# A change to a kernel

A Trainium2 kernel in raw Bass. Each change is traced through the code before it is run; then its result is given, and at the end why.

## The inputs

From the reference program:

~~~python
D_MODEL = 1024
BATCH = 1
SEQ = 256
DEPTH = 2
DEC_BATCH = 8
DEC_SEQ = 8
PAST_LEN = 2048
PAGE_SIZE = 128
D_MIX = 2 * D_MODEL
HG_WIDTH = D_MIX // 2
HG_KDIM = 128
HG_HEADS = HG_WIDTH // HG_KDIM
HG_VDIM = HG_WIDTH // HG_HEADS
HG_CHUNK = 32
LB_FLOOR = 1e-30
M_DINNER = D_MIX - HG_WIDTH
M_HEADDIM = 64
M_HEADS = M_DINNER // M_HEADDIM
M_DSTATE = 128
M_GROUPS = 2
CONV_W = 4
CONV_DIM = M_DINNER + 2 * M_GROUPS * M_DSTATE
M_CHUNK = 64
DT_MIN = 0.001
DT_MAX = 0.1
D_FF = 2816
EPS = 1e-6
PROJ_SIZES = (HG_HEADS * HG_KDIM, HG_HEADS * HG_KDIM, HG_HEADS * HG_VDIM, HG_HEADS * HG_VDIM, M_DINNER, CONV_DIM, M_HEADS)
D_PROJ = sum(PROJ_SIZES)
PROJ_SPLITS = tuple(int(s) for s in np.cumsum(PROJ_SIZES)[:-1])
kernel_name = "hymba_hgrn2_mamba2_macaron_step"
_drawn_inputs = setup_inputs
def setup_inputs(seed: int = 0) -> dict:
    key = jax.random.key(seed)
    ks = jax.random.split(key, 24)
    f32 = jnp.float32
    def nrm(k, shape, fan):
        return jax.random.normal(k, shape, f32) * (fan ** -0.5)
    def gauss(k, shape, s=1.0):
        return jax.random.normal(k, shape, f32) * s
    dt = jnp.exp(jax.random.uniform(ks[9], (DEPTH, M_HEADS), f32) * (math.log(DT_MAX) - math.log(DT_MIN)) + math.log(DT_MIN))
    return {
        "x_prompt": gauss(ks[0], (BATCH, SEQ, D_MODEL)),
        "x_sample": gauss(ks[1], (DEC_BATCH, DEC_SEQ, D_MODEL)),
        "state_hgrn": gauss(ks[2], (DEPTH, DEC_BATCH, HG_HEADS, HG_KDIM, HG_VDIM), 0.5),
        "state_ssm": gauss(ks[3], (DEPTH, DEC_BATCH, M_HEADS, M_HEADDIM, M_DSTATE), 0.5),
        "state_conv": gauss(ks[4], (DEPTH, DEC_BATCH, CONV_W - 1, CONV_DIM)),
        "w_in": nrm(ks[5], (DEPTH, D_MODEL, D_PROJ), D_MODEL),
        "hg_lb_logits": gauss(ks[6], (DEPTH, HG_HEADS * HG_KDIM)),
        "conv_w": nrm(ks[7], (DEPTH, CONV_W, CONV_DIM), CONV_W),
        "conv_b": gauss(ks[8], (DEPTH, CONV_DIM), 0.02),
        "dt_bias": dt + jnp.log(-jnp.expm1(-dt)),
        "a_log": jnp.log(jax.random.uniform(ks[10], (DEPTH, M_HEADS), f32, minval=1.0, maxval=16.0)),
        "d_skip": 1.0 + gauss(ks[11], (DEPTH, M_HEADS), 0.1),
        "hg_norm_w": 1.0 + gauss(ks[12], (DEPTH, HG_WIDTH), 0.05),
        "ssm_norm_w": 1.0 + gauss(ks[13], (DEPTH, M_DINNER), 0.05),
        "w_out": nrm(ks[14], (DEPTH, D_MIX, D_MODEL), D_MIX),
        "ffn1_w_gate": nrm(ks[15], (DEPTH, D_MODEL, D_FF), D_MODEL),
        "ffn1_w_up": nrm(ks[16], (DEPTH, D_MODEL, D_FF), D_MODEL),
        "ffn1_w_down": nrm(ks[17], (DEPTH, D_FF, D_MODEL), D_FF),
        "ffn2_w_gate": nrm(ks[18], (DEPTH, D_MODEL, D_FF), D_MODEL),
        "ffn2_w_up": nrm(ks[19], (DEPTH, D_MODEL, D_FF), D_MODEL),
        "ffn2_w_down": nrm(ks[20], (DEPTH, D_FF, D_MODEL), D_FF),
        "norm_gain": 1.0 + gauss(ks[21], (DEPTH, 6, D_MODEL), 0.05),
    }
def setup_inputs(seed=0):
    import zlib
    import numpy as np
    out = dict(_drawn_inputs(seed))
    spreads = {}
    factors = {}
    for name, (base, spread) in spreads.items():
        noise = np.random.default_rng([zlib.crc32(name.encode()), seed]).standard_normal(out[name].shape)
        drawn = base * np.exp(spread * noise) if base else spread * noise
        out[name] = __import__('jax').numpy.asarray(drawn.astype(out[name].dtype))
    for name, factor in factors.items():
        out[name] = (out[name] * factor).astype(out[name].dtype)
    return out
~~~

## The kernel

This version passes the check below. Parts that the changes do not touch are left out, as marked.

~~~python
from contextlib import ExitStack
import concourse.bass as bass
from concourse import mybir
F32 = mybir.dt.float32
F32R = mybir.dt.float32r
I32 = mybir.dt.int32
U8 = mybir.dt.uint8
ACT = mybir.ActivationFunctionType
ALU = mybir.AluOpType
ds = bass.ds
P = 128
LAYERS = 2
D = 1024
DT_ = D // P
# ... lines 15 to 17 left out
T = SEQ + NS
# ... lines 19 to 23 left out
MH, HD = 16, 64
PAIRS = MH // 2
CT = 12
# ... lines 27 to 51 left out
C_GAIN, C_HGN, C_SSN, C_CB, C_CW, C_LBF, C_OML, C_DSK, C_DTB, C_A, C_END = (
# ... lines 53 to 58 left out
ENTRY, END = (7, 0, 1, 2, 3, 4, 5, 6), tuple(range(DT_))
SPLIT_AT = (0, 8, 12)
HALF_T = T // 2
ROWS = ((slice(0, 128), slice(0, 2)), (slice(0, 64), slice(2, 3)))
class Signal:
    def __init__(self, ctx, nc, name, per_layer, before=0):
        self.sem = ctx.enter_context(nc.semaphore(name))
        self.per_layer, self.before = per_layer, before
    def after(self, l, n):
        return l * self.per_layer + (n + self.before)
# ... lines 69 to 71 left out
def build(nc, a, o, ctx):
    base = (nc.sbuf_base + 31) // 32 * 32
    top = nc.sbuf_usable_end
    def place(name, shape, dtype, at):
        size = 4 if dtype in (F32, F32R, I32) else 1
        n = size
        for s in shape[1:]:
            n *= s
        assert at + n <= top, (name, at + n, top)
        return nc.alloc_sbuf_tensor_at(name, shape, dtype, offset=at), (at + n + 31) // 32 * 32
    at = base
    X, at = place("X", [P, DT_, T], F32, at)
    at_xh = at
    XH, at = place("XH", [P, DT_, T], F32R, at)
    at_xl = at
    XL, at = place("XL", [P, DT_, T], F32R, at)
    at_hh = at
    HH, at = place("HH", [P, FT, T], F32R, at)
    at_hl = at
    HL, at = place("HL", [P, FT, T], F32R, at)
    RAW, at = place("RAW", [P, 2, UNIT], F32, at)
    WH, at = place("WH", [P, 2, UNIT], F32R, at)
    WL, at = place("WL", [P, 2, UNIT], F32R, at)
    IDENT, at = place("IDENT", [P, P], F32, at)
    ONES, at = place("ONES", [P, P], F32, at)
    TRI, at = place("TRI", [P, P], F32, at)
    USTR, at = place("USTR", [P, P], F32, at)
    TRI8, at = place("TRI8", [NS, NS], F32, at)
    USTR8, at = place("USTR8", [NS, NS], F32, at)
    TRI8P, at = place("TRI8P", [NS, P], F32, at)
    MASKC, at = place("MASKC", [P, TREE_END, 32], U8, at)
    BLK4, at = place("BLK4", [NS, NB // 2], F32, at)
    SEL, at = place("SEL", [P, HG, P], F32, at)
    PALL, at = place("PALL", [P, LAYERS, C_END], F32, at)
    PAR, at = place("PAR", [P, C_END], F32, at)
    EPST, at = place("EPST", [P, 1], F32, at)
# ... lines 108 to 118 stand in the diff
    REM, at = place("REM", [P, 4, MH], F32, at)
    DREM, at = place("DREM", [P, 2, MH], F32, at)
    CUMS, at = place("CUMS", [P, 3, MH], F32, at)
    arena = at
    XROW, e = place("XROW", [P, 3, D], F32, arena)
    PROWA, ep = place("PROWA", [NROW_A, LAYERS, P], F32, at_hl)
    PROWB, ep = place("PROWB", [48, LAYERS, P], F32, ep)
    PROWC, ep = place("PROWC", [1, 3, LAYERS, MH], F32, ep)
# ... lines 127 to 136 left out
    MS, e = place("MS", [P, DT_, T], F32, arena)
    SQ, e = place("SQ", [P, DT_, T], F32, e)
# ... lines 139 to 222 left out
    PS = ctx.enter_context(nc.psum_tensor("PS", [P, 8, 512], F32))
# ... lines 224 to 227 left out
    def sig(name, per_layer=0, before=0):
        return Signal(ctx, nc, name, per_layer, before)
# ... lines 230 to 235 left out
    bank_free = sig("bank_free", 6)
# ... lines 237 to 246 left out
    bank_done = sig("bank_done", 3 * (DT_ - 1))
    postsq_ready = sig("postsq_ready", 3 * DT_)
    sqsum_ready = sig("sqsum_ready", 3 * (DT_ - 2))
# ... lines 250 to 252 left out
    scaled_ready = sig("scaled_ready", 24)
# ... lines 254 to 305 left out
    dsel_ready = sig("dsel_ready")
    ah_ready = sig("ah_ready", 8)
# ... lines 308 to 310 left out
    dtr_ready = sig("dtr_ready", 1)
    dturn_ready = sig("dturn_ready", 1)
    dt_step = sig("dt_step", 20)
# ... lines 314 to 320 stand in the diff
    pads_ready = sig("pads_ready", 3)
    xb_ready = sig("xb_ready", 12)
    z_ready = sig("z_ready", 4)
    acc_ready = sig("acc_ready", CT)
    tap_ready = sig("tap_ready", 3 * CT)
    xc_ready = sig("xc_ready", 6)
# ... lines 327 to 373 left out
    def unit(u0, i=None, step=2):
        if i is None:
            return u0 % 2, u0, u0 // 2
        return u0 % 2, i * step + u0, i * (step // 2) + u0 // 2
    @block.sync
    def _(sp):
# ... lines 380 to 392 left out
        def ffn(l, up, down, g, u_, d):
# ... lines 394 to 396 left out
            for j in range(5):
                fetch_rows(l, a[d], unit(down, j), j * 512)
                fetch_rows(l, a[d], unit(down + 1, j), j * 512 + 256)
            fetch_rows(l, a[d], unit(down + 10), 10 * 256)
# ... lines 401 to 412 left out
        for l in range(LAYERS):
# ... lines 414 to 443 left out
        for c in range(4):
            d = slice(2 * P * c, 2 * P * c + 2 * P)
# ... lines 446 to 450 left out
    def _(pool):
# ... lines 452 to 455 left out
        pool.wait_ge(const_step.sem, 8)
        nc.gpsimd.tensor_tensor(DSEL[:], IDENT[:, 0:MH], IDENT[:, 32:32 + MH], ALU.add).then_inc(dsel_ready.sem, 1)
# ... lines 458 to 463 stand in the diff
        def parted_queries(l, g):
            pool.wait_ge(w_ready.sem, w_ready.after(l, g * 16 + 16))
            nc.gpsimd.memset(QM[:], 0.0).then_inc(qm_ready.sem, 1)
            pool.wait_ge(qm_ready.sem, qm_ready.after(l, 3 * g + 1))
            for r in range(2):
                c = slice(SL * r, SL * r + SL)
# ... lines 470 to 472 left out
        def hgrn(l, g):
# ... lines 474 to 478 left out
            one = ONES[:, 0:1].rearrange("p (a b) -> p a b", a=1).broadcast_to([P, HG, T])
# ... lines 480 to 486 left out
            for h in range(HG):
# ... lines 488 to 492 left out
                nc.gpsimd.tensor_tensor(VM[:], *blocked(VTOK[0:NS, 2, h * KD:(h + 1) * KD], KD),
                                        ALU.mult).then_inc(vm_ready.sem, 1)
                if h == 0:
                    parted_queries(l, g)
                if g == 1 and h == 0:
                    nc.gpsimd.memset(XB[:, :, 0:CW - 1], 0.0).then_inc(zeros_ready.sem, 1)
                pool.wait_ge(qs_ready.sem, qs_ready.after(l, g * 4 + h + 1))
                s = HSIN[g][h % 3]
                nc.gpsimd.tensor_tensor(
                    s[:], s[:],
                    PROJ[g][0][:, h, SEQ + SL - 1:T:SL].rearrange("p (b o) -> p b o", o=1).broadcast_to([P, NB, KD]),
                    ALU.mult).then_inc(decayed.sem, 1)
        def blocked_keys(g):
            nc.gpsimd.tensor_tensor(
                BMK[:], BTOK[0:NS, 2, g * P:(g + 1) * P].rearrange("p (o v) -> p o v", o=1).broadcast_to([NS, NB // 2, P]),
                BLK4[:].rearrange("p (b o) -> p b o", o=1).broadcast_to([NS, NB // 2, P]), ALU.mult).then_inc(bmk_ready.sem, 1)
        def mamba(l):
            pool.wait_ge(xb_ready.sem, xb_ready.after(l, 12))
            pool.wait_ge(upd_ready.sem, upd_ready.after(l, 8))
            nc.gpsimd.tensor_tensor(CS[:, :, 0:3], XB[:, :, SEQ:PADP],
                                    ONES[:, 0:1].rearrange("p (a b) -> p a b", a=1).broadcast_to([P, CT, 3]),
# ... lines 514 to 522 left out
            for r in range(2):
                c = slice(SL * r, SL * r + SL)
# ... lines 525 to 533 left out
            for j, n in enumerate(TURNS[:2]):
# ... lines 535 to 539 left out
                nc.gpsimd.tensor_tensor(
                    WX[0:tn, n, :].rearrange("p (h d) -> p h d", d=HD),
                    DTX[0:tn, n, :].rearrange("p (h d) -> p h d", d=HD),
                    REM[0:tn, n, :].rearrange("p (h o) -> p h o", o=1).broadcast_to([tn, MH, HD]),
                    ALU.mult).then_inc(wx_ready.sem, 1)
            for i in range(PAIRS):
# ... lines 546 to 549 left out
                nc.gpsimd.tensor_tensor(
                    s[:], s[:],
                    DEC[:, i % 2].rearrange("p (b o) -> p b o", o=1).broadcast_to([P, NB, P]),
# ... lines 553 to 556 left out
        def ffn(l, f):
            def pair(j, par):
                pool.wait_ge(sg_ready.sem, sg_ready.after(l, j) + 1)
                nc.gpsimd.tensor_tensor(SR[:, par], SG[:, par],
                                        RINV[:].rearrange("p (o t) -> p o t", o=1).broadcast_to([P, 2, T]),
# ... lines 562 to 566 left out
        for l in range(LAYERS):
# ... lines 568 to 573 left out
    def _(act):
        def copy(out, in_, scale=1.0):
            return nc.scalar.activation(out, in_, ACT.Copy, scale=scale)
# ... lines 577 to 595 left out
        nc.scalar.preload_act_table_set("natural_log_exp_and_others")
# ... lines 597 to 609 left out
        def inverse_root(l, n, to, ps):
            act.wait_ge(stat_ready.sem, stat_ready.after(l, n))
            nc.scalar.activation(to, ps, ACT.Ln, bias=EPST[:], scale=1.0 / D).then_inc(root_ready.sem, 1)
            act.wait_ge(root_ready.sem, root_ready.after(l, n))
            nc.scalar.activation(RINV[:], RINV[:], ACT.Exp, scale=-0.5).then_inc(rinv_ready.sem, 1)
        def pre_norm(l, i):
# ... lines 616 to 626 left out
            if i == 1:
                split_hi(l, ahead(unit(U_IN)))
                for c in range(4):
# ... lines 630 to 636 stand in the diff
                else:
                    act.wait_ge(unit_done.sem, unit_done.after(l, last_unit + 1))
                nc.scalar.activation(SQ[:, m], PS[:, m, 0:T], ACT.Square).then_inc(postsq_ready.sem, 1)
            inverse_root(l, 2 * i + 2, RINV[:].rearrange("p (b t) -> p b t", b=2), PS[:, 0:2, T:T + HALF_T])
        def ffn(l, f, up, down):
# ... lines 642 to 657 left out
            act.wait_ge(h_ready.sem, h_ready.after(l, 11 * f + 11))
            copy(HH[:, 20:22, :], HF[:, 0]).then_inc(hh_ready.sem, 1)
# ... lines 660 to 665 stand in the diff
            elif l + 1 < LAYERS:
                split_hi(l + 1, unit(0))
# ... lines 668 to 673 left out
        def projected(l, g, c):
# ... lines 675 to 680 left out
            h = slice(2 * (c % 2), 2 * (c % 2) + 2)
            pre, kf, qf, vf, go = PROJ[g]
            if c < 2:
                if g == 0:
# ... lines 685 to 688 left out
                    h, ps = slice(0, HG), FS[:]
                nc.scalar.activation(pre[:, h], ps, ACT.Sigmoid).then_inc(fsig_ready.sem, 1)
                nc.scalar.activation(kf[:, h], ps, ACT.Sigmoid, scale=-1.0).then_inc(fsig_ready.sem, 1)
            elif c < 4:
# ... lines 693 to 695 left out
            elif c < 6:
# ... lines 697 to 713 left out
                act.wait_ge(vturn_ready.sem, vturn_ready.after(l, g * 3 + j + 1))
                copy(VTOK[0:tn, n, :], PS[0:tn, (4, 5, 2)[j], :]).then_inc(vtok_ready.sem, 1)
        def newest_tap(l, q):
            if q == 0:
                act.wait_ge(pads_ready.sem, pads_ready.after(l, 3))
                act.wait_ge(zeros_ready.sem, zeros_ready.after(l, 1))
            act.wait_ge(xb_ready.sem, xb_ready.after(l, 4 * q + 4))
            for c in range(4):
                k = 4 * q + c
                nc.scalar.activation(ACC[q][:, c, 0:CVW], XB[:, k, CW - 1:XBW], ACT.Identity, bias=col(C_CB + k),
                                     scale=col(C_CW + 3 * CT + k)).then_inc(acc_ready.sem, 1)
# ... lines 725 to 736 left out
        def tops(l, g):
            act.wait_ge(picked.sem, picked.after(l, (g + 1) * TREE_END))
            for j in range(4):
                p = slice(32 * j, 32 * j + 32)
                copy(APR[p, :, :, p].rearrange("p n h t -> p (n h) t"), APC[p, 0:2].rearrange("p n h t -> p (n h) t")).then_inc(apr_ready.sem, 1)
            for j in range(2):
                p = slice(32 * j, 32 * j + 32)
                copy(ASM[p, :, p], APC[p, 2]).then_inc(apr_ready.sem, 1)
            act.wait_ge(score_ready.sem, score_ready.after(l, g * 8 + 7))
            for j in (0, 2):
                p, c = slice(32 * j, 32 * j + 32), slice(32 * j + 32, 32 * j + 64)
# ... lines 748 to 752 left out
        def hgrn(l, g):
# ... lines 754 to 759 left out
            if g == 0:
                hgrn_state_in(l, 0, 2)
                values(l, 0)
                nc.scalar.preload_act_table_set("sigmoid_and_others")
# ... lines 764 to 783 left out
            for h in range(HG):
                beside(9 + h)
                if h == 3:
                    nc.scalar.preload_act_table_set("natural_log_exp_and_others")
# ... lines 788 to 797 left out
            nc.scalar.activation(RTO[:], PS[:, 4, 0:T], ACT.Ln, bias=EPST[:], scale=1.0 / KD).then_inc(oroot_ready.sem, 1)
            act.wait_ge(oroot_ready.sem, oroot_ready.after(l, g + 1))
            nc.scalar.activation(RTO[:], RTO[:], ACT.Exp, scale=-0.5).then_inc(orinv_ready.sem, 1)
            nc.scalar.preload_act_table_set("silu_and_others")
# ... lines 802 to 812 left out
        def softplus(l):
            nc.scalar.preload_act_table_set("natural_log_exp_and_others")
# ... lines 815 to 822 left out
        def mamba(l):
# ... lines 824 to 831 left out
            for r in (slice(0, MH), slice(32, 32 + MH)):
                copy(CUMT[r, :], PS[r, 0, 0:T]).then_inc(cum_ready.sem, 1)
            for r, n in ROWS:
                copy(CUMS[r, n], PS[r, 1, 64:112].rearrange("p (n h) -> p n h", h=MH)[:, n]).then_inc(cum_ready.sem, 1)
# ... lines 836 to 846 left out
            def decays(i):
# ... lines 848 to 855 left out
                for h in range(2):
                    r = slice(HD * h, HD * h + HD)
# ... lines 858 to 906 left out
            nc.scalar.activation(SQS[:, 0:2], SQS[:, 0:2], ACT.Exp, scale=-0.5).then_inc(srinv_ready.sem, 1)
# ... lines 908 to 938 left out
        for c in range(4):
            d = slice(2 * P * c, 2 * P * c + 2 * P)
# ... lines 941 to 944 left out
    def _(dve):
        V = nc.vector
        def split_lo(l, u):
            slot, n, _ = u
            dve.wait_ge(hi_ready.sem, hi_ready.after(l, n) + 1)
            V.tensor_tensor(WL[:, slot, :], RAW[:, slot, :], WH[:, slot, :].bitcast(F32), ALU.subtract).then_inc(lo_ready.sem, 1)
# ... lines 951 to 964 left out
        V.tensor_tensor(FIT[:], IT[:], IS[:], ALU.subtract).then_inc(const_step.sem, 1)
        dve.wait_ge(const_step.sem, 4)
        V.tensor_copy(FIX[:], IX[:]).then_inc(const_step.sem, 1)
        V.tensor_scalar(IDENT[:], FIT[:], 0.0, None, ALU.is_equal).then_inc(const_step.sem, 1)
# ... lines 969 to 981 left out
        V.tensor_copy(MASK[:, 0], IDENT[:]).then_inc(const_step.sem, 1)
        V.tensor_tensor(MASK[:, 1:8], FGE[:, 0:7], FGE[:, 1:8], ALU.subtract).then_inc(const_step.sem, 1)
# ... lines 984 to 988 left out
        for j in range(4):
            p = slice(32 * j, 32 * j + 32)
            V.tensor_copy(MASKC[p], MASK[p, 0:TREE_END, p])
        for h in range(2):
            r, c = slice(32 * h, 32 * h + 32), slice(4 * h, 4 * h + 4)
            V.tensor_tensor(BLK4[r], FB[r, 0, c], FB[r, 1, c], ALU.subtract).then_inc((const_step, consts_done)[h].sem, 1)
# ... lines 995 to 1003 left out
        pc = PS[:, 7, PROWC_AT:PROWC_AT + 6 * MH].rearrange("p (n l h) -> p n l h", n=3, l=LAYERS)
        V.tensor_copy(PALL[:, :, C_DTB:C_DTB + MH], pc[:, 0]).then_inc(params_done.sem, 1)
        V.tensor_copy(PALL[:, :, C_A:C_A + MH], pc[:, 1]).then_inc(params_done.sem, 1)
        for h in range(2):
            r = slice(HD * h, HD * h + HD)
# ... lines 1009 to 1014 left out
        V.tensor_tensor(LBW[:, 3], LBW[:, 0], LBW[:, 2], ALU.subtract).then_inc(lb_step.sem, 1)
        V.tensor_tensor(LBW[:, 4], LBW[:, 1], LBW[:, 2], ALU.subtract).then_inc(lb_step.sem, 1)
        dve.wait_ge(params_done.sem, 9)
        def lower_bounds():
            dve.wait_ge(lb_exp.sem, 2)
            V.tensor_tensor(LBW[:, 5], LBW[:, 3], LBW[:, 4], ALU.add).then_inc(lb_step.sem, 1)
# ... lines 1021 to 1026 left out
            V.tensor_tensor(LBW[:, 5], LBW[:, 3], LBW[:, 4], ALU.add).then_inc(lb_step.sem, 1)
            V.tensor_tensor(LBW[:, 0], LBW[:, 3], LBW[:, 3], ALU.subtract).then_inc(lb_step.sem, 1)
            dve.wait_ge(lb_step.sem, 9)
            V.tensor_tensor(LBW[:, 1], LBW[:, 5], LBW[:, 3], ALU.subtract).then_inc(lb_step.sem, 1)
            dve.wait_ge(lb_step.sem, 10)
            V.tensor_scalar(PALL[:, :, C_LBF:C_LBF + 8], LBW[:, 0:2], LB_FLOOR, None, ALU.max).then_inc(lb_step.sem, 1)
            V.tensor_scalar(PALL[:, :, C_OML:C_OML + 8], LBW[:, 0:2], -1.0, 1.0, ALU.mult, ALU.add).then_inc(lb_step.sem, 1)
            V.tensor_scalar(PALL[:, :, C_A:C_A + MH], PALL[:, :, C_A:C_A + MH], -1.0, None, ALU.mult).then_inc(lb_step.sem, 1)
            dve.wait_ge(lb_step.sem, 13)
        def pre_norm(l):
            dve.wait_ge(rinv_ready.sem, rinv_ready.after(l, 3))
            def low(c):
                dve.wait_ge(xh_ready.sem, xh_ready.after(l, SPLIT_AT[1] + c + 1))
                V.tensor_tensor(XL[:, 2 * c:2 * c + 2], XN[:, 2 * c:2 * c + 2], XH[:, 2 * c:2 * c + 2].bitcast(F32),
                                ALU.subtract).then_inc(xl_ready.sem, 1)
            for k in range(DT_):
                V.scalar_tensor_tensor(XN[:, k], X[:, k], gain(l, 2, k), RINV[:], ALU.mult, ALU.mult).then_inc(xn_ready.sem, 1)
                if k == 3:
                    split_lo(l, ahead(unit(U_IN)))
                    low(0)
                if k in (5, 7):
                    low(k // 2 - 1)
            low(3)
        def low_gained(l, i, n):
# ... lines 1051 to 1056 left out
            V.scalar_tensor_tensor(lo[:, k], X[:, k], gain(l, 2 * i, k), hi[:, k].bitcast(F32), ALU.mult, ALU.subtract
                                   ).then_inc((al_ready if i == 1 else xl_ready).sem, 1)
        def post_norm(l, i, last_unit):
            for m in range(1, DT_ - 1):
                dve.wait_ge(postsq_ready.sem, postsq_ready.after(l, 8 * i + m + 1))
# ... lines 1062 to 1067 stand in the diff
            order = ENTRY if l + 1 < LAYERS or i < 2 else END
            def scale(n):
                k = order[n]
                if k == 6:
                    dve.wait_ge(bank_free.sem, bank_free.after(l, 2 * i + 2))
                V.scalar_tensor_tensor(MS[:, k], PS[:, k, 0:T], gain(l, 2 * i + 1, k), RINV[:], ALU.mult, ALU.mult).then_inc(scaled_ready.sem, 1)
            def add(n):
                k = order[n]
# ... lines 1076 to 1086 stand in the diff
                split_lo(l, unit(last_unit + 2))
            elif l + 1 < LAYERS:
                split_lo(l + 1, unit(1))
        def ffn(l, f, up, down):
            def pair(j, par, hl, gate, up_):
# ... lines 1092 to 1094 left out
                V.tensor_tensor(SG[:, par], PS[:, 4 * par:4 * par + 2, 0:T],
                                RINV[:].rearrange("p (o t) -> p o t", o=1).broadcast_to([P, 2, T]), ALU.mult).then_inc(gr_ready.sem, 1)
                split_lo(l, ahead(gate))
# ... lines 1098 to 1100 left out
                split_lo(l, ahead(up_))
                dve.wait_ge(hh_ready.sem, hh_ready.after(l, j) + 1)
                V.tensor_tensor(HL[:, hl, :], HF[:, par], HH[:, hl, :].bitcast(F32), ALU.subtract).then_inc(hl_ready.sem, 1)
            with dve.Fori(0, 5) as i:
                for s in range(2):
                    pair(i * 2 + (11 * f + s), s, ds(i * 4 + 2 * s, 2), unit(up + 2 * s, i, 4), unit(up + 2 * s + 1, i, 4))
            pair(11 * f + 10, 0, slice(20, 22), unit(up + 20), unit(up + 21))
            with dve.Fori(0, 4) as i:
# ... lines 1109 to 1118 stand in the diff
                return v[:, :, 0, :], v[:, :, 1, :]
            v = buf[:, :, 0:SEQ].rearrange("p h (n two m) -> p h n two m", two=2, m=m)
            return v[:, :, :, 0, :], v[:, :, :, 1, :]
        def last(half, m):
            return (half[:, :, m - 1:m] if len(half.shape) == 3 else half[:, :, :, m - 1:m]).broadcast_to(list(half.shape))
        def pick(l, g, i):
            b = 3 * (i % 2)
            q = V.copy_predicated(APC[:, 0:2].rearrange("p n h t -> p (n h) t"), MASKC[:, i:i + 1, :].broadcast_to([P, 2 * HG, 32]),
                                  PS[:, b, 0:2 * HG * 32].rearrange("p (h t) -> p h t", t=32))
            if i < 4:
                q = V.copy_predicated(APC[0:NS, 2], MASKC[0:NS, i:i + 1, :].broadcast_to([NS, HG, 32]),
                                      PS[0:NS, b, 2 * HG * 32:3 * HG * 32].rearrange("p (h t) -> p h t", t=32))
            q.then_inc(picked.sem, 1)
        def decays(l, g):
            pre, kf = PROJ[g][0:2]
            dve.wait_ge(fsig_ready.sem, fsig_ready.after(l, g * 4 + 2))
            for h in range(HG):
                w = [col(g * 4 + (b + h)) for b in (C_OML, C_LBF)]
                V.tensor_scalar(pre[:, h], pre[:, h], w[0], w[1], ALU.mult, ALU.add).then_inc(fk_ready.sem, 1)
                V.tensor_scalar(kf[:, h], kf[:, h], w[0], None, ALU.mult).then_inc(fk_ready.sem, 1)
        def older_tap(l, q, j):
            for c in range(4):
# ... lines 1141 to 1146 left out
                V.scalar_tensor_tensor(acc, XB[:, k, j:j + CVW], col(C_CW + CT * j + k), acc, ALU.mult, ALU.add).then_inc(tap_ready.sem, 1)
# ... lines 1148 to 1157 left out
        def hgrn(l, g):
            PRE, KF, QF, _, GO = PROJ[g]
            def beside(place):
                for j, half in HALVES[place]:
                    if half and j <= LAST_UNIT[g]:
                        split_lo(l, ahead(unit(U_IN + 8 + 8 * g + j)))
# ... lines 1164 to 1191 left out
            for h in range(HG):
                q = V.scalar_tensor_tensor(S2[:, h], S1[:, h], PRE[:, h, SEQ - 1:SEQ], PS[:, 5, h * KD:(h + 1) * KD], ALU.mult, ALU.add)
            q.then_inc(s2_ready.sem, 1)
            beside(7)
            for h in range(HG):
# ... lines 1197 to 1204 left out
                V.tensor_tensor(s, s, PS[:, 4:6, :], ALU.add).then_inc(snew_ready.sem, 1)
# ... lines 1206 to 1221 left out
            c = slice(4 * g, 4 * g + 4)
            V.tensor_tensor(HL[:, c, :], SQO[:], HH[:, c, :].bitcast(F32), ALU.subtract).then_inc(ohl_ready.sem, 1)
            beside(15)
        def first_projected(l):
            dve.wait_ge(unit_done.sem, unit_done.after(l, U_IN + 2))
            for c in range(2):
                V.tensor_tensor(FS[:, 2 * c:2 * c + 2], PS[:, 2 * c:2 * c + 2, 0:T],
                                RINV[:].rearrange("p (o t) -> p o t", o=1).broadcast_to([P, 2, T]), ALU.mult).then_inc(fs_ready.sem, 1)
        def dt_first(l):
            dve.wait_ge(dturn_ready.sem, dturn_ready.after(l, 1))
            for r, n in ROWS:
                V.tensor_tensor(DTW[r, 0, n], PS[r, 0, T:T + 48].rearrange("p (n h) -> p n h", h=MH)[:, n],
                                PAR[r, C_DTB:C_DTB + MH].rearrange("p (o h) -> p o h", o=1).broadcast_to([r.stop, n.stop - n.start, MH]),
                                ALU.add).then_inc(dt_step.sem, 1)
# ... lines 1236 to 1238 left out
        def dt_rest(l):
# ... lines 1240 to 1244 left out
            step(2, lambda r, n: V.tensor_scalar(DTW[r, 1, n], DTW[r, 2, n], 1.0, -1.0, ALU.add, ALU.add))
# ... lines 1246 to 1248 left out
            step(6, lambda r, n: V.scalar_tensor_tensor(DTW[r, 3, n], DTW[r, 1, n], 0.0, DTW[r, 3, n], ALU.is_equal, ALU.add))
            step(7, lambda r, n: V.tensor_tensor(DTW[r, 3, n], DTW[r, 3, n], DTW[r, 2, n], ALU.mult))
            step(8, lambda r, n: V.scalar_tensor_tensor(DTT[r, n], DTW[r, 0, n], 0.0, DTW[r, 3, n], ALU.max, ALU.add))
            step(9, lambda r, n: V.tensor_tensor(
                AT[r, n], DTT[r, n],
                PAR[r, C_A:C_A + MH].rearrange("p (o h) -> p o h", o=1).broadcast_to([r.stop, n.stop - n.start, MH]), ALU.mult))
# ... lines 1255 to 1261 stand in the diff
                for h in range(2):
                    q = V.tensor_scalar(ST[:, i % 2, n, h] if n < 2 else STS[0:NS, i % 2, h], PS[0:tn, 4 + h, t0:t0 + tn],
                                        CUMS[0:tn, n, 2 * i + h:2 * i + h + 1], 0.0, ALU.subtract, ALU.min)
                if n:
# ... lines 1266 to 1271 stand in the diff
            spans(l, 0)
            dve.wait_ge(rem_ready.sem, rem_ready.after(l, 3))
            V.tensor_tensor(DREM[:, 0], DTT[:, 0, :], REM[:, 3, :], ALU.mult).then_inc(dtx_ready.sem, 1)
            V.tensor_tensor(DREM[:, 1], DTT[:, 1, :], REM[:, 1, :], ALU.mult).then_inc(dtx_ready.sem, 1)
            def scaled(out, j, tn, by):
                b = 3 if j == 1 else 0
                V.tensor_tensor(out.rearrange("p (h d) -> p h d", d=HD),
                                PS[0:tn, b:b + 2, :].rearrange("p b (h d) -> p (b h) d", d=HD),
                                by.rearrange("p (h o) -> p h o", o=1).broadcast_to([tn, MH, HD]),
# ... lines 1281 to 1290 left out
            for j, n in enumerate(TURNS):
# ... lines 1292 to 1295 left out
                V.tensor_tensor(GM[0:tn, n, :, 0:tn], PS[0:tn, b, c:c + 2 * P].rearrange("p (g t) -> p g t", g=2)[:, :, 0:tn],
                                tri[:].rearrange("p (o t) -> p o t", o=1).broadcast_to([tn, 2, tn]), ALU.mult).then_inc(gm_ready.sem, 1)
            dve.wait_ge(gm_ready.sem, gm_ready.after(l, 3))
            def weigh(i):
# ... lines 1300 to 1302 left out
                V.tensor_tensor(s, s, GM[:, 0:2, g:g + 1, :].broadcast_to([P, 2, 2, P]), ALU.mult).then_inc(st_ready.sem, 1)
                if 3 <= i < 7:
# ... lines 1305 to 1307 left out
                    c = slice(512 * (i - 3), 512 * (i - 3) + 512)
                    q = V.tensor_tensor(WL[:, slot, c], RAW[:, slot, c], WH[:, slot, c].bitcast(F32), ALU.subtract)
# ... lines 1310 to 1313 left out
                V.tensor_tensor(s, s, GM[0:NS, 2, g:g + 1, 0:NS].broadcast_to([NS, 2, NS]), ALU.mult).then_inc(st_ready.sem, 1)
            weigh(0)
            for i in range(PAIRS):
# ... lines 1317 to 1321 left out
                V.tensor_tensor(s, s, PS[:, 2:4, :], ALU.add).then_inc(ssm_new.sem, 1)
# ... lines 1323 to 1325 left out
                V.scalar_tensor_tensor(XC[:, i], XC[:, i], col(C_DSK + i), PS[:, 0, 0:T], ALU.mult, ALU.add).then_inc(ydone.sem, 1)
# ... lines 1327 to 1330 left out
            for g in range(2):
                dve.wait_ge(sqs_ready.sem, sqs_ready.after(l, g + 1))
                s = SQS[:, 4 * g:4 * g + 2]
                V.tensor_tensor(s, s, SQS[:, 4 * g + 2:4 * g + 4], ALU.add).then_inc(sqssum_ready.sem, 1)
            for g in range(2):
                dve.wait_ge(sqssum_ready.sem, sqssum_ready.after(l, g + 1))
                V.tensor_tensor(SQS[:, 4 * g], SQS[:, 4 * g], SQS[:, 4 * g + 1], ALU.add).then_inc(sqssum_ready.sem, 1)
            dve.wait_ge(srinv_ready.sem, srinv_ready.after(l, 1))
            for k in range(PAIRS):
                V.scalar_tensor_tensor(Z[:, k], Z[:, k], col(C_SSN + k), SQS[:, k // 4], ALU.mult, ALU.mult).then_inc(ysn_ready.sem, 1)
                if k == 1:
                    split_lo(l, unit(U_OUT + 2))
            for c in range(4):
                if c == 2:
                    split_lo(l, unit(U_OUT + 3))
# ... lines 1346 to 1352 stand in the diff
                split_lo(l, unit(0))
                for n in range(DT_):
                    low_gained(l, 0, n)
                split_lo(l, unit(1))
# ... lines 1357 to 1362 left out
            for c in range(8):
                if c == 1:
                    first_projected(l)
                if c == 2:
                    u = unit(U_IN + 2)
                    dve.wait_ge(unit_done.sem, unit_done.after(l, u[1]) + 1)
                    V.scalar_tensor_tensor(QF0[:, 0:2], PS[:, 4:6, 0:T], QSCALE,
                                           RINV[:].rearrange("p (o t) -> p o t", o=1).broadcast_to([P, 2, T]), ALU.mult, ALU.mult
# ... lines 1371 to 1373 left out
                if c:
                    split_lo(l, ahead(unit(U_IN + c)))
# ... lines 1376 to 1390 left out
    def _(pe):
        def hold_clock(bank, count):
            for _ in range(count):
                q = pe.matmul(PS[:, bank, T:T + P], IDENT[:], IDENT[:], start=True, stop=True)
            return q
        pe.wait_ge(const_step.sem, 6)
        hold_clock(7, 5)
# ... lines 1398 to 1400 left out
        for n, (t0, tn) in enumerate(TILES):
            pe.wait_ge(x_rows_in[min(n, 1)].sem, 32 if n else 16)
            for k in range(DT_):
                c = (k % 4) * P
                q = pe.transpose(PS[:, 2 * n + k // 4, c:c + tn], XROW[0:tn, n, k * P:(k + 1) * P], IDENT[0:tn, 0:tn])
            q.then_inc(x_turned.sem, 1)
        pe.wait_ge(params_in.sem, 16 * 9)
        for l in range(LAYERS):
            pe.transpose(PS[:, 6, l * NROW_A:(l + 1) * NROW_A], PROWA[:, l, :], IDENT[0:NROW_A, 0:NROW_A])
            pe.transpose(PS[:, 7, l * 48:(l + 1) * 48], PROWB[:, l, :], IDENT[0:48, 0:48])
# ... lines 1411 to 1413 left out
        hold_clock(4, 4)
# ... lines 1415 to 1419 left out
        def by_columns(l, u, banks, hi=XH, lo=XL):
            slot, n, _ = u
            pe.wait_ge(lo_ready.sem, lo_ready.after(l, n) + 1)
            for s, b in enumerate(banks):
                for k in range(DT_):
                    q = dense(PS[:, b, 0:T], slot, k * 256 + s * P, hi[:, k], lo[:, k], k == 0, k == DT_ - 1)
            q.then_inc(unit_done.sem, 1)
        def by_arrival(l, u, banks, i):
# ... lines 1428 to 1430 left out
            for n, k in enumerate(ENTRY):
# ... lines 1432 to 1438 left out
                else:
                    pe.wait_ge(ready.sem, ready.after(l, before + n + 1))
                    for s, b in enumerate(banks):
                        q = dense(PS[:, b, 0:T], slot, k * 256 + s * P, hi[:, k], lo[:, k], False, n == DT_ - 1)
                if n == DT_ - 1:
                    q.then_inc(unit_done.sem, 1)
                pe.wait_ge(presq_ready.sem, presq_ready.after(l, 8 * i + n + 1))
                q = pe.matmul(PS[:, 7, 0:T], ONES[:], SQ[:, k], start=(n == 0), stop=(n == DT_ - 1))
            q.then_inc(stat_ready.sem, 1)
        def half_unit(l, u, bank, s, part=range(DT_)):
            slot, n, _ = u
            pe.wait_ge(lo_ready.sem, lo_ready.after(l, n) + 1)
            for k in part:
                q = dense(PS[:, bank, 0:T], slot, k * 256 + s * P, XH[:, k], XL[:, k], k == 0, k == DT_ - 1)
            if s and part[-1] == DT_ - 1:
                q.then_inc(unit_done.sem, 1)
        def by_rows(l, u, k, first=False):
            slot, n, _ = u
            pe.wait_ge(lo_ready.sem, lo_ready.after(l, n) + 1)
            for kk in range(2):
                hi, lo = ((HH[:, k + kk, :], HL[:, k + kk, :]) if isinstance(k, int) else
                          (HH[:, ds(k + kk, 1), :].rearrange("p o t -> p (o t)"), HL[:, ds(k + kk, 1), :].rearrange("p o t -> p (o t)")))
                for m in range(DT_):
                    q = dense(PS[:, m, 0:T], slot, kk * D + m * P, hi, lo, first and kk == 0, False)
            q.then_inc(unit_done.sem, 1)
        def by_rows_last(l, u, k):
            slot, n, _ = u
            pe.wait_ge(lo_ready.sem, lo_ready.after(l, n) + 1)
            for m in range(DT_):
                for kk in range(2):
                    q = dense(PS[:, m, 0:T], slot, kk * D + m * P, HH[:, k + kk, :], HL[:, k + kk, :], False, kk == 1)
# ... lines 1470 to 1476 stand in the diff
                else:
                    pe.wait_ge(postsq_ready.sem, postsq_ready.after(l, 8 * i + 8))
# ... lines 1479 to 1481 left out
            hold_clock(6, 12).then_inc(bank_free.sem, 1)
        def ffn(l, f, up, down):
# ... lines 1484 to 1495 left out
            slot, n, _ = unit(down)
# ... lines 1497 to 1504 left out
            with pe.Fori(0, 4) as i:
                by_rows(l, unit(down + 1, i), i * 4 + 2)
                by_rows(l, unit(down + 2, i), i * 4 + 4)
            by_rows(l, unit(down + 9), 18)
            pe.wait_ge(hl_ready.sem, hl_ready.after(l, 11 * f + 11))
            by_rows_last(l, unit(down + 10), 20)
# ... lines 1511 to 1521 left out
        def turn(src, n, bank, sem):
            t0, tn = TILES[n]
            for h in range(HG):
                q = pe.transpose(PS[0:tn, bank, h * KD:(h + 1) * KD], src[:, h, t0:t0 + tn], IDENT[:])
            q.then_inc(sem.sem, 1)
        def first_heads(l):
            for c in range(8):
# ... lines 1529 to 1537 left out
                elif c < 3:
                    by_columns(l, unit(U_IN + c), (2 * c, 2 * c + 1), HH, HL)
                elif c == 3:
                    pe.wait_ge(xl_ready.sem, xl_ready.after(l, SPLIT_AT[2]))
                    half_unit(l, unit(U_IN + c), 6, 0)
                    pe.wait_ge(dtr_ready.sem, dtr_ready.after(l, 1))
                    pe.wait_ge(fs_ready.sem, fs_ready.after(l, 1))
                    pe.wait_ge(dsel_ready.sem, 3)
                    for n, (t0, tn) in enumerate(TILES):
                        q = pe.matmul(PS[0:tn, 0, T + n * MH:T + (n + 1) * MH], DTR[:, t0:t0 + tn], DSEL[:], start=True, stop=True)
                    q.then_inc(dturn_ready.sem, 1)
                    half_unit(l, unit(U_IN + c), 7, 1)
                else:
                    by_columns(l, unit(U_IN + c), (2 * (c % 4), 2 * (c % 4) + 1))
                if c == 2:
# ... lines 1553 to 1556 left out
                    for k in range(DT_):
# ... lines 1558 to 1563 left out
        def hgrn(l, g):
# ... lines 1565 to 1596 left out
            if g == 1:
                for c in range(3):
                    q = pe.transpose(PS[:, 5, c * 96:(c + 1) * 96], CROW[:, c * P:(c + 1) * P], IDENT[0:96, 0:96])
# ... lines 1600 to 1608 left out
            for n, s in enumerate((sp1_ready, sp2_ready)):
# ... lines 1610 to 1612 left out
                for h in range(HG):
                    c = slice(h * KD, (h + 1) * KD)
# ... lines 1615 to 1617 left out
            for h in range(HG):
                c = slice(h * KD, (h + 1) * KD)
# ... lines 1620 to 1629 left out
                for r in range(2):
                    for j in range(4):
                        p = slice(32 * j, 32 * j + 32)
# ... lines 1633 to 1640 left out
                for b in range(2):
                    r = slice(32 * b, 32 * b + 32)
# ... lines 1643 to 1646 left out
                pe.matmul(PS[:, h, SEQ:T].rearrange("p (j c) -> p j c", c=2 * SL), YT[:, h % 2],
                          IDENT[:].rearrange("p (j c) -> p j c", c=32)[:, :, 0:2 * SL], start=False, stop=True,
# ... lines 1649 to 1663 left out
        def mamba(l):
# ... lines 1665 to 1681 left out
            def running_sums(i):
                if i:
# ... lines 1684 to 1696 stand in the diff
            q.then_inc(csturn_ready.sem, 1)
            pe.wait_ge(z_ready.sem, z_ready.after(l, 2))
            running_sums(0)
            pe.wait_ge(z_ready.sem, z_ready.after(l, 3))
            def turned(j):
                t0, tn = TILES[TURNS[j]]
                b, bb = (3, 5) if j == 1 else (0, 2)
                for k in range(10):
# ... lines 1705 to 1707 left out
                    q = pe.transpose(PS[0:tn, (b + k // 4) if k < 8 else bb, c:c + P], XC[:, k, t0:t0 + tn], IDENT[:])
# ... lines 1709 to 1737 left out
            def weighted_back(i):
                pe.wait_ge(yx_ready.sem, yx_ready.after(l, 4 * i + 4))
                pe.matmul(PS[:, 0, P:SEQ], YX[:, 0].rearrange("p h d -> p (h d)"), IDENT[:], start=False, stop=True,
                          skip_group_check=True)
                pe.matmul(PS[:, 0, SEQ:T].rearrange("p (j c) -> p j c", c=2 * SL), YX[:, 1].rearrange("p h d -> p (h d)"),
                          IDENT[:].rearrange("p (j c) -> p j c", c=32)[:, :, 0:2 * SL], start=False, stop=True,
                          skip_group_check=True).then_inc(y_ready.sem, 1)
            for i in range(PAIRS):
                g = i // 4
                cc = slice(i * P, (i + 1) * P)
# ... lines 1748 to 1750 left out
                for b in range(NB):
                    q = pe.transpose(PS[:, 6 + b // 4, (b % 4) * P:(b % 4 + 1) * P], SIN[i % 4][:, b], IDENT[:])
# ... lines 1753 to 1766 left out
                for b in range(2):
                    r = slice(32 * b, 32 * b + 32)
# ... lines 1769 to 1775 left out
                for r in range(2):
                    for j in range(4):
                        p = slice(32 * j, 32 * j + 32)
# ... lines 1779 to 1809 left out
            for m in range(DT_):
# ... lines 1811 to 1818 left out
        for l in range(LAYERS):
# ... lines 1820 to 1825 left out
        for c in range(4):
            pe.wait_ge(x_ready.sem, x_ready.after(LAYERS, 0) - 6 + 2 * c)
            for kk in range(2):
                for n, (t0, tn) in enumerate(TILES):
                    d = n * 2 * P + kk * P if n < 2 else kk * P
                    q = pe.transpose(PS[0:tn, 2 * c + n // 2, d:d + P], X[:, 2 * c + kk, t0:t0 + tn], IDENT[:])
# ... lines 1832 to 1835 left out
_OUTS = (("y_prompt", (1, SEQ, D)), ("y_sample", (NB, SL, D)),
         ("hgrn_prompt", (LAYERS, 1, HH_, KD, KD)), ("ssm_prompt", (LAYERS, 1, MH, HD, P)),
# ... lines 1838 to 1850 left out
~~~

## The check

Each version is built for the chip and then run in the instruction-level simulator with its race detector on. The run must end, and the outputs must be finite and agree with the reference within bounds. A version can fail by a data race, a semaphore race, a deadlock, NaN or inf, wrong values, a read of memory that it has not written, or a refusal by the build. The simulator fills memory that was never written with NaN and refuses most reads of bytes that still belong to an earlier tile. The race detector takes semaphore waits and drains, with what follows from them, as order. Queue order serves between TensorE's matmuls and transposes, except in the row-tile case below; on another engine it does not order a compute instruction's write after an earlier compute instruction's read, whatever the distance. It also counts as data races, when nothing orders them, two engines on one PSUM bank and 32-partition quadrant, reads included; two matmuls from different row tiles of one tiling mode into one bank and quadrant; and two Pool instructions in which different Q7 cores both read or both write the same 16 partitions, the cores being counted from each operand's start partition. A wait on an engine's compute instruction covers its earlier compute instructions. Most reads of SBUF or PSUM bytes last written under another tensor's name are refused, padding included.

## Change 1, to the kernel above

~~~diff
--- before.py
+++ after.py
@@ -108,11 +108,12 @@
     FREE, at = place("FREE", [P, 1], F32, at)
     FREEV, at = place("FREEV", [P, 1], F32, at)
     at_cumt = at
-    CUMT, at = place("CUMT", [32 + MH, T], F32, at)
+    CUMT, at = place("CUMT", [32 + MH, T], F32R, at)
     DTR, _ = place("DTR", [P, T], F32, at_cumt)
     RINV, at = place("RINV", [P, T], F32, at)
     WDT, at = place("WDT", [P, DT_, 32], F32, at)
     DSEL, at = place("DSEL", [P, MH], F32, at)
+    PICK, at = place("PICK", [32 + MH, MH], F32R, at)
     DTT, at = place("DTT", [P, 3, MH], F32, at)
     DTW, at = place("DTW", [P, 5, 3, MH], F32, at)
     AT, at = place("AT", [P, 3, MH], F32, at)
@@ -314,7 +315,7 @@
     dt_exp = sig("dt_exp", 4)
     remp_ready = sig("remp_ready", 1)
     rem_ready = sig("rem_ready", 3)
-    cum_ready = sig("cum_ready", 4)
+    cum_ready = sig("cum_ready", 5)
     crow_in = sig("crow_in", 16)
     cturn_ready = sig("cturn_ready", 1)
     zeros_ready = sig("zeros_ready", 1)
@@ -458,6 +459,8 @@
         for j in (2, 3):
             pool.wait_ge(dsel_ready.sem, j - 1)
             nc.gpsimd.tensor_tensor(DSEL[:], DSEL[:], IDENT[:, 32 * j:32 * j + MH], ALU.add).then_inc(dsel_ready.sem, 1)
+        pool.wait_ge(dsel_ready.sem, 3)
+        nc.gpsimd.tensor_copy(PICK[:], DSEL[0:32 + MH]).then_inc(dsel_ready.sem, 1)
         def blocked(src, n):
             return (src.rearrange("p (o v) -> p o v", o=1).broadcast_to([NS, NB // 2, n]),
                     BLK4[:].rearrange("p (b o) -> p b o", o=1).broadcast_to([NS, NB // 2, n]))
@@ -630,7 +633,6 @@
                     act.wait_ge(xn_ready.sem, xn_ready.after(l, 2 * c + 2))
                     copy(XH[:, 2 * c:2 * c + 2], XN[:, 2 * c:2 * c + 2]).then_inc(xh_ready.sem, 1)
         def post_norm(l, i, last_unit):
-            nc.scalar.preload_act_table_set("natural_log_exp_and_others")
             for m in range(DT_):
                 if m < DT_ - 1:
                     act.wait_ge(bank_done.sem, bank_done.after(l, 7 * i + m + 1))
@@ -660,6 +662,7 @@
             with act.Fori(0, 4) as i:
                 split_hi(l, unit(down + 2, i))
                 split_hi(l, unit(down + 3, i))
+            nc.scalar.preload_act_table_set("natural_log_exp_and_others")
             split_hi(l, unit(down + 10))
             if f == 0:
                 split_hi(l, unit(down + 11))
@@ -1062,6 +1065,10 @@
                 if m > 1:
                     dve.wait_ge(sqsum_ready.sem, sqsum_ready.after(l, 6 * i + m - 1))
                 V.tensor_tensor(SQ[:, 0], SQ[:, 0], SQ[:, m], ALU.add).then_inc(sqsum_ready.sem, 1)
+            if i < 2:
+                split_lo(l, unit(last_unit + 1))
+            elif l + 1 < LAYERS:
+                split_lo(l + 1, unit(0))
             dve.wait_ge(rinv_ready.sem, rinv_ready.after(l, 2 * i + 2))
             j = (1, 2, 0)[i]
             low = (lambda n: None) if i == 2 and l + 1 == LAYERS else (lambda n: low_gained(l + (i == 2), j, n))
@@ -1076,11 +1083,14 @@
                 dve.wait_ge(scaled_ready.sem, scaled_ready.after(l, 8 * i + n + 1))
                 V.tensor_tensor(X[:, k], X[:, k], MS[:, k], ALU.add).then_inc(x_ready.sem, 1)
             scale(0)
-            for n in range(DT_):
+            add(0)
+            scale(1)
+            low(0)
+            for n in range(1, DT_):
                 if n + 1 < DT_:
                     scale(n + 1)
                 add(n)
-                if n:
+                if n > 1:
                     low(n - 1)
             low(DT_ - 1)
             if i < 2:
@@ -1109,10 +1119,6 @@
                 split_lo(l, unit(down + 2, i))
                 split_lo(l, unit(down + 3, i))
             split_lo(l, unit(down + 10))
-            if f == 0:
-                split_lo(l, unit(down + 11))
-            elif l + 1 < LAYERS:
-                split_lo(l + 1, unit(0))
         def halves(buf, m):
             if m <= 4:
                 v = buf.rearrange("p h t -> p (h t)").rearrange("p (n two m) -> p n two m", two=2, m=m)
@@ -1255,7 +1261,7 @@
         def spans(l, i):
             dve.wait_ge(seg_ready.sem, seg_ready.after(l, i + 1))
             if i == 0:
-                dve.wait_ge(cum_ready.sem, cum_ready.after(l, 4))
+                dve.wait_ge(cum_ready.sem, cum_ready.after(l, 5))
             if i > 1:
                 dve.wait_ge(st_used.sem, st_used.after(l, i - 1))
             for n, (t0, tn) in enumerate(TILES):
@@ -1266,6 +1272,10 @@
                     q.then_inc(span_ready.sem, 1)
         def mamba(l):
             for q in (1, 2):
+                if q == 2:
+                    dve.wait_ge(cum_ready.sem, cum_ready.after(l, 2))
+                    r = slice(32, 32 + MH)
+                    V.tensor_tensor(CUMT[r, :], PS[r, 0, 0:T], CUMT[r, :].bitcast(F32), ALU.subtract).then_inc(cum_ready.sem, 1)
                 for j in range(3):
                     older_tap(l, q, j)
                 split_lo(l, ahead(unit(U_IN + 22 + q)))
@@ -1346,7 +1356,7 @@
                 dve.wait_ge(yh_ready.sem, yh_ready.after(l, c + 1))
                 V.tensor_tensor(HL[:, 8 + 2 * c:10 + 2 * c, :], Z[:, 2 * c:2 * c + 2], HH[:, 8 + 2 * c:10 + 2 * c, :].bitcast(F32),
                                 ALU.subtract).then_inc(yl_ready.sem, 1)
-            for i in range(4, 9):
+            for i in range(4, 8):
                 split_lo(l, unit(U_OUT + i))
         for l in range(LAYERS):
             if l == 0:
@@ -1470,7 +1480,7 @@
                 q.then_inc((bank_done if m < DT_ - 1 else unit_done).sem, 1)
         def post_stat(l, i):
             pe.wait_ge(postsq_ready.sem, postsq_ready.after(l, 8 * i + 5))
-            hold_clock(4, 3).then_inc(bank_free.sem, 1)
+            hold_clock(4, 1).then_inc(bank_free.sem, 1)
             for m in (0, DT_ - 1):
                 if m == 0:
                     pe.wait_ge(sqsum_ready.sem, sqsum_ready.after(l, 6 * i + 6))
@@ -1684,13 +1694,12 @@
                     pe.wait_ge(span_ready.sem, span_ready.after(l, 2 * i))
                     pe.wait_ge(e_ready.sem, e_ready.after(l, 4 * i))
                 for h in range(2):
-                    r = slice(32 * h, 32 * h + MH)
-                    c = 32 * h + 2 * i + h
-                    q = pe.matmul(PS[:, 4 + h, 0:T], IDENT[r, c:c + 1].broadcast_to([MH, P]), CUMT[r, :], start=True, stop=True)
+                    c = 2 * i + h
+                    q = pe.matmul(PS[:, 4 + h, 0:T], PICK[:, c:c + 1].broadcast_to([32 + MH, P]), CUMT[:], start=True, stop=True)
                 q.then_inc(seg_ready.sem, 1)
             pe.wait_ge(z_ready.sem, z_ready.after(l, 1))
             by_columns(l, unit(U_IN + 24), (6, 7))
-            pe.wait_ge(cum_ready.sem, cum_ready.after(l, 4))
+            pe.wait_ge(cum_ready.sem, cum_ready.after(l, 5))
             pe.wait_ge(cs_ready.sem, cs_ready.after(l, 2))
             for c in range(CT):
                 q = pe.transpose(PS[0:27, c // 4, (c % 4) * P:(c % 4 + 1) * P], CS[:, c, :], IDENT[:])
~~~

### Trace

1. The diff, hunk by hunk.
- SBUF: CUMT changes from F32 to F32R and keeps shape [48, T]. DTR still sits at `at_cumt`. PICK [48, 16] F32R is new, 64 bytes per partition.
- `cum_ready` goes from 4 to 5 per layer.
- Pool: after `dsel_ready` 3, a `tensor_copy` of DSEL[0:48] into PICK raises it to 4.
- ACT: the Ln/Exp table preload moves from `post_norm` to the tail of `ffn`.
- DVE `post_norm`: `split_lo` of the next unit is placed before the `rinv_ready` wait. The order at the head of the scale/add/low sequence changes.
- DVE `ffn`: the splits of `down + 11` and of the next layer's unit 0 are removed.
- DVE `spans`: waits for 5 instead of 4.
- DVE `mamba`: at q == 2 there is a new subtract into CUMT rows 32:48.
- DVE output units: `range(4, 9)` becomes `range(4, 8)`.
- PE: `hold_clock(4, 3)` becomes `(4, 1)`. `running_sums` now contracts 48 rows of PICK and CUMT into banks 4 and 5, and the later wait asks for 5.

2. Pool copy. DSEL is built by `DSEL = IDENT[:, 0:16] + IDENT[:, 32:48]`, then +64 and +96. `pool.wait_ge(dsel_ready.sem, 3)` covers the final write before the copy reads it. Both operands start at partition 0, in SBUF. PICK row h and row 32+h are 1 in column h, and rows 16..31 are all 0. The values 0 and 1 survive F32R exactly.

3. Does PE read PICK before it is written? PE's printed DSEL wait stops at 3, which does not cover the fourth increment. In the same layer, however, PE must pass hgrn work fed by later Pool outputs. Pool emits PICK before any of its layer work, and a wait on a later Pool instruction covers earlier ones. The PE waits on VM or QM lie in omitted lines, so this is likely closed.

4. The high/low arithmetic. ACT runs `for r in (slice(0, MH), slice(32, 32 + MH)): copy(CUMT[r, :], PS[r, 0, 0:T])`. After two increments rows 0:16 and rows 32:48 both hold the rounded value. DVE waits for `after(l, 2)`, that is 2 at l=0 and 7 at l=1, then writes PS minus the rounded value into rows 32:48. Head h then receives row h times 1 plus row 32+h times 1, high plus low. Column c = 2i+h runs over 0, 1 at i=0, 6, 7 at i=3 and 14, 15 at i=7. The arithmetic is right for the rows named.

5. Can the wait for 2 be met by other increments? Before DVE's own increment, only ACT raises `cum_ready`: two for CUMT and then two for CUMS. DVE's comes after its wait. The total per layer is 2+2+1 = 5, and every other printed waiter asks for 5. The previous layer's five are all in before ACT reaches the next set if `spans` has passed. The counts close.

6. Bank conflict of the subtract: it reads bank 0, partitions 32:48. ACT's concurrent CUMS copies read bank 1, columns 64:112, a different bank. PE's CS transposes into banks 0..2 follow `cum_ready.after(l, 5)`, which includes DVE's read. ACT's own CUMT reads of bank 0 are covered by the wait for 2. No conflict is visible. The operands are one PSUM and one SBUF tensor, so at most one comes from PSUM.

7. Which CUMT bytes does the new matmul read? The old form took `CUMT[r, :]` with r = 0:16 or 32:48, precisely the rows ACT writes. The new form is `q = pe.matmul(PS[:, 4 + h, 0:T], PICK[:, c:c + 1].broadcast_to([32 + MH, P]), CUMT[:], ...)`, and CUMT[:] is rows 0..47. Who writes rows 16..31? ACT's loop gives 0..15 and 32..47, and DVE's new line gives 32..47. No added line touches 16..31.

8. Could those rows hold something harmless? DTR is placed by `place("DTR", [P, T], F32, at_cumt)`: the same start, T four-byte columns, all 128 partitions. PE reads `DTR[:, t0:t0 + tn]` over all partitions in `first_heads`, after `dtr_ready`, so DTR has been written on rows 16..31 earlier in the same layer. When `running_sums(0)` runs, rows 16..31 of these bytes were last written under the name DTR. The checker refuses most reads of bytes last written under another tensor's name. Were they never written, they would be NaN, and the zero in PICK would not cancel it, since 0 times NaN is NaN. Either way the read is bad.

9. Could an omitted line fill CUMT rows 16..31? A fill would have to come after DTR's use in each layer, and the earlier code had no reader for those rows. The printed ACT block writes CUMT in full view and the diff adds no fill. No printed line closes the question, so the fault stands, first met at l=0, `running_sums(0)`, h=0.

10. Moved splits. `unit(last_unit + 1)`: for i=0 the last unit is `down + 10`, so this is `down + 11`, the one removed from `ffn`. For i=1 it replaces U_OUT+8 dropped from the range, if the last is U_OUT+7. For i=2 it is unit 0 of layer l+1, again the removed one. Each is split once, and ACT's `split_hi` for them precedes `post_norm`. The following `unit(last_unit + 2)` still comes later. No wait is orphaned.

11. The reordered head: scale(0) brings `scaled_ready` to 1, add(0) waits for 8i+1, scale(1), low(0). Then n=1 does scale(2), add(1) with no low; n=2 does scale(3), add(2), low(1); n=7 does add(7), low(6), and low(7) follows. Each of the eight chunks is scaled, added and split once, in the old relative order. This holds.

12. The preload: between its new place and the Ln lie copies and Squares, which the Trainium skill's "ScalarE: Activation LUTs" treats as cheap filler in the sets. For i=1 the last transcendental before is the Exp on SQS. It affects time only.

13. The hold count falls from 3 matmuls to 1 and still increments `bank_free` once. Could DVE's wait at q == 2 deadlock? It needs PE's cumulative sums, which need AT from `dt_rest`. The call site of `dt_rest` and those PE lines are left out, so no cycle can be shown.

14. Weighing. The certain fault is the widened CUMT read over rows 16..31, whose bytes belong to DTR; it occurs on every schedule in the first layer. The PICK ordering and the new DVE wait are only unproved. The forecast is a refused read at the first `running_sums` matmul.

Verdict before the run: it reads memory that it has not written, or goes out of bounds (chance of passing: 6 in 100).

### Result

The version failed with a data race.

~~~text
PsumBankConflict: PSUM bank conflict (core 0): PE WRITE(PS) and the earlier DVE READ(PS) both use PSUM bank 0, partitions 0-31, and nothing orders them: the earlier instruction is DVE instruction #149 and engine PE is only synchronized with DVE instructions through #148.
Prior Instruction I-3179 : DVE TensorScalarPtr out=[dt.float32@MS_98_set:[[2560, 128], [1, 320]]] in=[dt.float32@PS_set:[[4096, 128], [1, 320]], dt.float32@PALL_67_set+8:[[360, 128], [1, 1]], dt.float32@RINV_74_set:[[320, 128], [1, 320]]] op0=AluOpType.mult reverse0=False op1=AluOpType.mult reverse1=False apply_transpose=False is_tensor_scalar_addr=False is_scalar_tensor_tensor=True is_tensor_tensor_scan=False negate_second_output=False  update:S[scaled_ready]++1
Current Instruction I-5774 :  PE Matmult wait:S[ah_ready]>=1 out=[dt.float32@PS_set:[[4096, 128], [1, 320]]] in=[dt.float32r@HH_52_set+2240:[[7040, 128], [1, 320]], dt.float32r@WH_55_set+3840:[[4096, 128], [1, 128]]] start_tensor_calc=True stop_tensor_calc=False tile_size=(128, 128) tile_position=(0, 0) 
~~~

## Trying a fix

PE writes PS bank 0 while DVE #149, the scale with op0 mult that reads `PS[:, 0]` into `MS[:, 0]`, may still run. PE knows DVE only through #148. In `ENTRY`, bank 0 is `scale(1)`. The old head ran scale(0), scale(1), add(0). The change's `add(0)`, `scale(1)` puts the x_ready increment first, so ACT can raise ah_ready to 1 and release the k = 7 product (HH+2240 = 7 * 320). The line `low(0)` has also moved before `scale(2)`, which reads bank 1. One PE wait for three scales at `by_arrival` covers both banks, all three norms and the layer change, and keeps the new head. Apart from the message, steps 7 to 9 stand: `CUMT[:]` reads rows 16 to 31 last written as DTR. Zeros must be written there after DTR's use and before the copies.

~~~diff
--- before.py
+++ after.py
@@ -316,5 +316,5 @@
     remp_ready = sig("remp_ready", 1)
     rem_ready = sig("rem_ready", 3)
-    cum_ready = sig("cum_ready", 5)
+    cum_ready = sig("cum_ready", 6)
     crow_in = sig("crow_in", 16)
     cturn_ready = sig("cturn_ready", 1)
@@ -833,4 +833,6 @@
             nc.scalar.activation(REM[:, 3], PS[:, 1, 48:64], ACT.Exp).then_inc(rem_ready.sem, 1)
             nc.scalar.activation(ECX[:], PS[:, 1, 80:144].rearrange("p (n c) -> p n c", c=32)[:, :, 0:MH], ACT.Exp).then_inc(ecx_ready.sem, 1)
+            copy(CUMT[0:32, :], IDENT[0:32, 64:65].broadcast_to([32, T])).then_inc(cum_ready.sem, 1)
+            act.wait_ge(cum_ready.sem, cum_ready.after(l, 1))
             for r in (slice(0, MH), slice(32, 32 + MH)):
                 copy(CUMT[r, :], PS[r, 0, 0:T]).then_inc(cum_ready.sem, 1)
@@ -1262,5 +1264,5 @@
             dve.wait_ge(seg_ready.sem, seg_ready.after(l, i + 1))
             if i == 0:
-                dve.wait_ge(cum_ready.sem, cum_ready.after(l, 5))
+                dve.wait_ge(cum_ready.sem, cum_ready.after(l, 6))
             if i > 1:
                 dve.wait_ge(st_used.sem, st_used.after(l, i - 1))
@@ -1274,5 +1276,5 @@
             for q in (1, 2):
                 if q == 2:
-                    dve.wait_ge(cum_ready.sem, cum_ready.after(l, 2))
+                    dve.wait_ge(cum_ready.sem, cum_ready.after(l, 3))
                     r = slice(32, 32 + MH)
                     V.tensor_tensor(CUMT[r, :], PS[r, 0, 0:T], CUMT[r, :].bitcast(F32), ALU.subtract).then_inc(cum_ready.sem, 1)
@@ -1436,4 +1438,6 @@
             q.then_inc(unit_done.sem, 1)
         def by_arrival(l, u, banks, i):
+            if l or i:
+                pe.wait_ge(scaled_ready.sem, scaled_ready.after(l, 8 * i - 5))
             slot, n, _ = u
             pe.wait_ge(lo_ready.sem, lo_ready.after(l, n) + 1)
@@ -1700,5 +1704,5 @@
             pe.wait_ge(z_ready.sem, z_ready.after(l, 1))
             by_columns(l, unit(U_IN + 24), (6, 7))
-            pe.wait_ge(cum_ready.sem, cum_ready.after(l, 5))
+            pe.wait_ge(cum_ready.sem, cum_ready.after(l, 6))
             pe.wait_ge(cs_ready.sem, cs_ready.after(l, 2))
             for c in range(CT):
~~~

The count 24l + 8i - 5 names the third scale of the preceding post norm, so banks 0 and 1 are free before PE writes them. Those scales need nothing later from PE, so no cycle arises. IDENT column 64 is zero on rows 0 to 31. The fill makes cum_ready 1+2+2+1 = 6, with waits 3 and 6 to match. A left-out wait on cum_ready or the place of the new DVE wait could still hide a fault. Chance of passing: 66 in 100.

The patched version passed the check.

The run found no conflict on either bank and no fault in the new cum_ready counts; the patched version was not run on a chip. The message named bank 0 alone, so the need to wait for `scale(2)` before bank 1 was inferred, with PE's lines for the first chunk left out. It cures the race and keeps the early `add(0)`, but chunk 7's product into bank 0 now also waits for `scale(2)`, losing that overlap. Putting `scale(1)` back before `add(0)` and `scale(2)` back before `low(0)` was the other place. The ACT path to ah_ready was a guess at left-out lines. No run tested the CUMT fill alone.

## Why change 1 failed

The rule is in the check's text and in the Trainium skill's page "PSUM — Partial Sum Buffer": two engines on one bank and quadrant need order. Before the change, the `x_ready` increment of `add(0)` came after `scale(1)` and so covered its read. On a chip an overlap would raise `PSUM_COLLISION` or spoil the read. `scale(1)` has only to finish before an ACT step and PE's start, so an overlap is a matter of timing.

The trace in hindsight. Step 11 went wrong. It said each chunk keeps "the old relative order" and closed with "This holds". It counted scales, adds and lows, and never asked which engine `x_ready` releases or which bank was still to be read. `ENTRY`, `PS[:, k, 0:T]` in `scale` and the `x_ready` increment in `add` were all printed. PE's per-chunk structure in `by_arrival` suggested that its work starts on the first chunk, though its branch for that chunk was left out.

Steps 9 and 14 ranked the CUMT read first, although `post_norm` of i = 0 comes before `mamba` in the layer. Step 12 also overstates its source: the skill page names copy, but not Square, among the cheap functions found in every set. That slip has no part in the failure.

The CUMT finding of steps 7 to 9 is sound on the printed lines, but no run reached it. The patched version fills rows 16 to 31 under the name CUMT, so its pass does not show what the unfilled read would have done. The PICK order that step 3 left open stayed as it was, and the patched version passed with it.

To carry over. When a change moves a signalling instruction ahead of a PSUM access on the same engine, list what that signal had covered through later engines, and check whether another engine's next access to that bank and quadrant starts on it.
